# A change to a kernel

A Trainium2 kernel in Tile. Each change is traced through the code before it is run; then its result is given, and at the end why.

## The inputs

From the reference program:

~~~python
D_MODEL = 1024
BATCH = 1
SEQ = 1024
DEPTH = 1
EPS = 1e-6
A_WIDTH = 768
A_GROUPS = 4
A_GROUP_DIM = A_WIDTH // A_GROUPS
CHUNK = 128
B_PATTERNS = ((128, 1), (512, 4), (2048, 16))
B_GROUPS = len(B_PATTERNS)
B_HEADS_PER_GROUP = 4
B_HEADS = B_GROUPS * B_HEADS_PER_GROUP
B_HEAD_DIM = 64
B_QKV_WIDTH = B_HEADS * B_HEAD_DIM
B_OUT_WIDTH = B_HEADS_PER_GROUP * B_HEAD_DIM
BLOCK = 128
MEM_LEN = 256
M_HEADS = 4
M_HEAD_DIM = 128
M_WIDTH = M_HEADS * M_HEAD_DIM
N_BRANCHES = 3
REL_BUCKETS = 32
REL_MAX_DISTANCE = 2048
IN_SIZES = (A_WIDTH, A_WIDTH, A_WIDTH,
            B_QKV_WIDTH, B_QKV_WIDTH, B_QKV_WIDTH, B_OUT_WIDTH,
            M_WIDTH, M_WIDTH,
            N_BRANCHES * D_MODEL)
IN_TOTAL = sum(IN_SIZES)
kernel_name = "hybrid_sgu_dilated_memory_block"
_first_inputs = setup_inputs
_narrow_inputs = setup_inputs
~~~

The reference program's inputs, by name, type and shape:

~~~text
x: float32 [1, 1024, 1024]
mem: float32 [1, 256, 1024]
norm_w: float32 [1024]
w_in: float32 [1024, 8960]
gate_b: float32 [3, 1024]
a_v_norm_w: float32 [768]
a_v_norm_b: float32 [768]
a_spatial_w: float32 [4, 128, 128]
a_spatial_b: float32 [4, 128]
b_q_norm_w: float32 [64]
b_k_norm_w: float32 [64]
rel_bias: float32 [32, 12]
mem_norm_w: float32 [1024]
m_w_kv: float32 [1024, 1024]
m_q_norm_w: float32 [128]
m_k_norm_w: float32 [128]
proj_a: float32 [768, 1024]
proj_b: float32 [256, 1024]
proj_m: float32 [512, 1024]
w_out: float32 [1024, 1024]
~~~

## The kernel

This version passes the check below. Parts that the changes do not touch are left out, as marked.

~~~python
import math
from collections import deque
from contextlib import ExitStack
import numpy as np
import concourse.bass as bass
import concourse.tile as tile
from concourse import mybir
from concourse.masks import make_identity
from concourse._compat import with_exitstack
F32 = mybir.dt.float32
F32R = mybir.dt.float32r
I32 = mybir.dt.int32
AF = mybir.ActivationFunctionType
ALU = mybir.AluOpType
AX = mybir.AxisListType
PSUM = bass.MemoryType.PSUM
DRAM = bass.MemoryType.DRAM
P = 128
D = 1024
S = 1024
KT = D // P
EPS = 1e-6
NEG = -1e30
DIL = (1, 4, 16)
MEM = 256
AW = 768
PW = 384
WW = 512
PAIRS = 21
WARM = 17
LAGS = (0, 2, 4, 6, 7)
MLAGS = (0, 1, 2, 4, 6, 8)
CLAGS = (0, 1, 2, 4)
MSTART = 9
CSTART = 22
CLATE = 30
@with_exitstack
def hybrid_block(
# ... lines 39 to 42 left out
    memT: bass.AP,
    w_mq: bass.AP,
    w_kv: bass.AP,
    w_n: bass.AP,
# ... lines 47 to 58 left out
):
    nc = tc.nc
    V, A, G, T = nc.vector, nc.scalar, nc.gpsimd, nc.tensor
    const = ctx.enter_context(tc.tile_pool(name="const", bufs=1))
    small = ctx.enter_context(tc.tile_pool(name="small", bufs=3))
    wpool = ctx.enter_context(tc.tile_pool(name="wpool", bufs=1))
    ps = ctx.enter_context(tc.tile_pool(name="ps", bufs=2, space=PSUM))
    dram = ctx.enter_context(tc.tile_pool(name="dram", bufs=1, space=DRAM))
    hstack = ExitStack()
    hpool = hstack.enter_context(tc.tile_pool(name="hpool", bufs=1))
    rpool = ctx.enter_context(tc.tile_pool(name="rpool", bufs=2, side="right"))
    ident = const.tile([P, P], F32, name="ident")
    make_identity(nc, ident)
    ones = const.tile([P, P], F32, name="ones")
    V.memset(ones, 1.0)
    eps_c = const.tile([P, 1], F32, name="eps_c")
    V.memset(eps_c, EPS)
    warm = const.tile([P, 1], F32, name="warm")
    A.activation(out=warm, in_=eps_c, func=AF.Sqrt)
    colt = const.tile([P, 32], F32, name="colt")
    nw, mw = colt[:, 0:8], colt[:, 8:16]
    lnw, lnb = colt[:, 20:26], colt[:, 26:32]
    wk, wmq, wmk = colt[:, 17:18], colt[:, 18:19], colt[:, 19:20]
    wq8 = const.tile([P, 1], F32, name="wq8")
    gb = const.tile([P, 24], F32, name="gb")
    def load_consts():
        nc.sync.dma_start(out=colt, in_=cols)
        V.tensor_single_scalar(out=wq8, in_=colt[:, 16:17], scalar=0.125, op=ALU.mult)
        nc.sync.dma_start(out=gb, in_=gate_b)
        V.tensor_single_scalar(out=gb, in_=gb, scalar=0.5, op=ALU.mult)
    idle = ps.tile([P, 512], F32, name="idle", tag="sc")
    for _ in range(WARM):
        T.matmul(idle[:, :P], lhsT=ones, rhs=ones, start=True, stop=True)
    HH = hpool.tile([P, 3, 4, 512], F32R, name="HH")
    HL = hpool.tile([P, 3, 4, 512], F32R, name="HL")
    h12 = [rpool.tile([P, 4, 512], F32R, name=f"h12{c}", tag="r") for c in "hl"]
    def hx(k, j):
        t = slice(j % 4 * P, j % 4 * P + P)
        if k < 4 and j >= 4:
            return h12[0][:, k, t], h12[1][:, k, t]
        b = k // 4 + j // 4
        return HH[:, b, k % 4, t], HL[:, b, k % 4, t]
    pages = []
    def page(shape, name, dtype=F32, tag="pg", **kw):
        return pages[-1].tile(shape, dtype, name=name, tag=tag, **kw)
    def rsqrt(a, n, scale):
        V.tensor_scalar(out=a, in0=a, scalar1=scale, scalar2=EPS, op0=ALU.mult, op1=ALU.add)
        y = small.tile([P, 32], F32, name="rs_y", tag="rs_y", bufs=2)[:, :n]
        t = small.tile([P, 32], F32, name="rs_t", tag="rs_t", bufs=2)[:, :n]
        V.tensor_single_scalar(out=y.bitcast(I32), in_=a.bitcast(I32), scalar=1, op=ALU.logical_shift_right)
        V.tensor_scalar(out=y.bitcast(I32), in0=y.bitcast(I32), scalar1=-1.0,
                        scalar2=float(0x5F3759DF), op0=ALU.mult, op1=ALU.add)
        for it in range(3):
            V.tensor_tensor(out=t, in0=y, in1=y, op=ALU.mult)
            V.tensor_tensor(out=t, in0=t, in1=a, op=ALU.mult)
            V.tensor_scalar(out=t, in0=t, scalar1=-0.5, scalar2=1.5, op0=ALU.mult, op1=ALU.add)
            V.tensor_tensor(out=a if it == 2 else y, in0=y, in1=t, op=ALU.mult)
    def split(hi, lo, y, eng=None):
        A.copy(out=hi, in_=y)
        (eng or V).tensor_tensor(out=lo, in0=y, in1=hi.bitcast(F32), op=ALU.subtract)
    def raw(src, n, name):
        st = wpool.tile([P, WW], F32, name=f"ws_{name}", tag="ws", bufs=4)[:, :n]
        nc.sync.dma_start(out=st, in_=src)
        return st
    def parts(st, n, name, eng=None):
        hi = wpool.tile([P, WW], F32R, name=f"wh_{name}", tag="wh", bufs=9)[:, :n]
        lo = wpool.tile([P, WW], F32R, name=f"wl_{name}", tag="wl", bufs=9)[:, :n]
        split(hi, lo, st, eng)
        return hi, lo
    def piece(src, n, name):
        return parts(raw(src, n, name), n, name)
    def block(src, n, name):
        return [piece(src[:, k * n:(k + 1) * n], n, f"{name}_{k}") for k in range(KT)]
    def mm3(o, ah, al, bh, bl, first, last):
        T.matmul(o, lhsT=ah, rhs=bh, start=first, stop=False)
        T.matmul(o, lhsT=ah, rhs=bl, start=False, stop=False)
        T.matmul(o, lhsT=al, rhs=bh, start=False, stop=last)
    def load_cols(src, cw, name):
        n = cw // P
        kp = KT // n
        xs = []
        for i in range(n):
            xp = page([P, kp, cw], f"xs_{name}{i}")
            nc.sync.dma_start(out=xp, in_=src[:, i * kp * cw:(i + 1) * kp * cw].rearrange("p (k t) -> p k t", t=cw))
            xs.append(xp)
        return xs
    def squares(xs, cw, name, eng, levels=1):
        kp = KT // len(xs)
        kq = 512 // cw
        sqs = []
        for k in range(0, KT, kq):
            sq = wpool.tile([P, kq, cw], F32, name=f"xq_{name}{k}", tag="ws", bufs=4)
            A.activation(out=sq, in_=xs[k // kp][:, k % kp:k % kp + kq, :], func=AF.Square)
            sqs.append(sq)
        for _ in range(levels):
            h = len(sqs) // 2
            if h == 0:
                break
            for i in range(h):
                eng.tensor_tensor(out=sqs[i], in0=sqs[i], in1=sqs[h + i], op=ALU.add)
            sqs = sqs[:h]
        return [sq[:, k, :] for sq in sqs for k in range(kq)]
    def sum_squares(sqs, cw, name):
        pt = ps.tile([P, 512], F32, name=f"np_{name}", tag="tr")[:, :cw]
        for k, sq in enumerate(sqs):
            T.matmul(pt, lhsT=ones, rhs=sq, start=k == 0, stop=k == len(sqs) - 1)
        return pt
    def normalize(xs, pt, wcol, dst, cw, name, **kw):
        kp = KT // (cw // P)
        rs = page([P, 256], f"rs_{name}", **kw)[:, :cw]
        A.activation(out=rs, in_=pt, func=AF.Sqrt, scale=1.0 / D, bias=eps_c)
        V.reciprocal(out=rs, in_=rs)
        for k0 in range(0, KT, 4):
            xp, q = xs[k0 // kp], k0 % kp
            for k in range(4):
                V.scalar_tensor_tensor(out=xp[:, q + k, :], in0=xp[:, q + k, :], scalar=wcol[:, k0 + k:k0 + k + 1],
                                       in1=rs, op0=ALU.mult, op1=ALU.mult)
            for hi, lo, xv in dst(k0, xp[:, q:q + 4, :]):
                split(hi, lo, xv)
    class Unit:
        pass
    scr_q = dram.tile([S, 512], F32, name="scr_q")
    mss = const.tile([P, 32], F32, name="mss")
    cstack = ExitStack()
    cpool = cstack.enter_context(tc.tile_pool(name="cpool", bufs=1, side="right"))
    th_ = [cpool.tile([P, 4, 512], F32R, name=f"th{w}") for w in range(4)]
    tl_ = [cpool.tile([P, 4, 512], F32R, name=f"tl{w}") for w in range(4)]
    qstack, xstack = ExitStack(), ExitStack()
    qpool = qstack.enter_context(tc.tile_pool(name="qpool", bufs=2))
    pages.append(xstack.enter_context(tc.tile_pool(name="xpool", bufs=6, side="right")))
    widths = (128, 128, 256, 256, 256)
    xcs = []
    def load_x(i):
        o = sum(widths[:i]) * KT
        xcs.append(load_cols(xT[:, o:o + widths[i] * KT], widths[i], f"x{i}"))
    sq_ = {}
    def square_x(i):
        sq_[i] = squares(xcs[i], widths[i], f"x{i}", G if i in (2, 3) else V, int(i > 1))
    sm_ = {}
    def sum_x(i):
        sm_[i] = sum_squares(sq_[i], widths[i], f"x{i}")
    def norm_x(i):
        def dst(k0, xv):
            if i < 2:
                if i == 1 and k0 == 0:
                    return [(h12[0][:, :, 0:P], h12[1][:, :, 0:P], xv)]
                return [(HH[:, k0 // 4 + i, :, 0:P], HL[:, k0 // 4 + i, :, 0:P], xv)]
            cs = slice((i - 1) * P, i * P)
            if k0 == 0:
                return [(HH[:, 0, :, cs], HL[:, 0, :, cs], xv[:, :, 0:P]),
                        (h12[0][:, :, cs], h12[1][:, :, cs], xv[:, :, P:2 * P])]
            return [tuple(h[:, 1:3, :, cs].rearrange("p b k t -> p k b t") for h in (HH, HL))
                    + (xv.rearrange("p k (b t) -> p k b t", b=2),)]
        normalize(xcs[i], sm_[i], nw, dst, widths[i], f"x{i}", tag="rs", bufs=2)
    def sums(a):
        if a == 0:
            b11, b21, b12, b22 = (xcs[i][0][:, k:k + 4, :] for i in (0, 1) for k in (0, 4))
        else:
            b11, b12, b21, b22 = (xcs[a + 1][i][:, :, t:t + P] for i in (0, 1) for t in (0, P))
        eng = G if a < 3 else V
        eng.tensor_tensor(out=b11, in0=b12, in1=b11, op=ALU.subtract)
        eng.tensor_tensor(out=b12, in0=b22, in1=b12, op=ALU.subtract)
        eng.tensor_tensor(out=b22, in0=b22, in1=b11, op=ALU.subtract)
        eng.tensor_tensor(out=b21, in0=b21, in1=b22, op=ALU.subtract)
        cs = slice(a * P, (a + 1) * P)
        for w, b in enumerate((b11, b22, b12, b21)):
            split(th_[w][:, :, cs], tl_[w][:, :, cs], b)
    def proj_mq(j, between=None):
        pt = ps.tile([P, 512], F32, name=f"pq_{j}", tag="pj", bufs=4)
        for k in range(KT):
            if k == 5 and between is not None:
                sum_x(between)
            ah, al = hx(k, j)
            mm3(pt, ah, al, wq_[k][0], wq_[k][1], k == 0, k == KT - 1)
        n = qpool.tile([P, 512], F32, name=f"qnat{j}", tag="qn")
        jk = qpool.tile([P, P], F32, name=f"qjk{j}", tag="jk")
        A.copy(out=n, in_=pt)
        for hd in range(4):
            A.activation(out=jk, in_=pt[:, hd * P:(hd + 1) * P], func=AF.Square,
                         accum_out=mss[:, 4 * j + hd:4 * j + hd + 1])
        A.dma_start(out=scr_q[j * P:(j + 1) * P, :], in_=n)
    load_x(0)
    load_consts()
    wraw = [raw(w_mq[:, k * 512:(k + 1) * 512], 512, f"mq{k}") for k in range(4)]
    load_x(1)
    square_x(0)
    wq_ = [parts(wraw[k], 512, f"mq{k}") for k in range(3)]
    sum_x(0)
    norm_x(0)
    wq_.append(parts(wraw[3], 512, "mq3"))
    square_x(1)
    for k in range(4, 8):
        wq_.append(parts(raw(w_mq[:, k * 512:(k + 1) * 512], 512, f"mq{k}"), 512, f"mq{k}", G if k >= 6 else V))
    load_x(2)
    load_x(3)
    sum_x(1)
    square_x(2)
    norm_x(1)
    proj_mq(0, between=2)
    norm_x(2)
    square_x(3)
    sums(0)
    proj_mq(4, between=3)
    norm_x(3)
    load_x(4)
    sums(1)
    square_x(4)
    proj_mq(1, between=4)
    norm_x(4)
    proj_mq(5)
    sums(2)
    proj_mq(2)
    sums(3)
    pages.pop()
    xstack.close()
    proj_mq(6)
    proj_mq(3)
    proj_mq(7)
    qstack.close()
    def prepare_left(load, extra, ready):
        w = {}
        def loads(*blocks):
            for b in blocks:
                w[b] = load((11, 21, 22, 12).index(b))
        def sums():
            w["s"] = extra()
            V.tensor_tensor(out=w["s"], in0=w[21], in1=w[22], op=ALU.add)
            V.tensor_tensor(out=w[21], in0=w[11], in1=w[21], op=ALU.subtract)
            V.tensor_tensor(out=w[11], in0=w["s"], in1=w[11], op=ALU.subtract)
        def last():
            V.tensor_tensor(out=w[12], in0=w[12], in1=w[11], op=ALU.subtract)
        return {"load": lambda: loads(11, 12, 21, 22), "11": lambda: loads(11), "12": lambda: loads(12),
                "2": lambda: loads(21, 22), "sums": sums, "last": last,
                1: lambda: ready(w[11], 1), 2: lambda: ready(w[12], 2), 3: lambda: ready(w[12], 3), 4: lambda: ready(w[22], 4), 5: lambda: ready(w["s"], 5),
                6: lambda: ready(w[11], 6), 7: lambda: ready(w[21], 7)}
    scr_qk = [dram.tile([S, 512], F32, name=f"scr_qk{g}") for g in range(3)]
    scr_v = [dram.tile([S, 256], F32, name=f"scr_v{g}") for g in range(3)]
    scr_off = dram.tile([P, 6 * P], F32, name="scr_off")
    scr_sw = dram.tile([P, 4 * P], F32, name="scr_sw")
    scr_av = dram.tile([S, AW], F32, name="scr_av")
    naturals = [[(scr_qk[g], 256 * c, "n") for c in range(2)] for g in (2, 1, 0)]
    naturals += [[(scr_v[0], 0, ""), (scr_v[1], 0, "")], [(scr_v[2], 0, ""), (scr_av, 0, "a")],
                 [(scr_av, 256, "a"), (scr_av, 512, "a")]]
    avs = const.tile([P, 2 * KT], F32, name="avs")
    scr_us = [dram.tile([P, S], F32, name=f"scr_us{i}") for i in range(6)]
    scr_zm = dram.tile([4, P, S], F32, name="scr_zm")
    scr_zb = dram.tile([2, P, S], F32, name="scr_zb")
    scr_g = [[dram.tile([P, S], F32, name=f"scr_g{br}{dt}") for dt in range(KT)] for br in range(3)]
    pairs = ([("u", i) for i in range(6)] + [("m", i) for i in range(2)] + [("b", 0)]
             + [("g", br, dt) for br in (1, 2, 0) for dt in range(0, KT, 2)])
    h11, h21, h22 = ((HH[:, b], HL[:, b]) for b in range(3))
    rights = [h11, h21, (th_[1], tl_[1]), (th_[2], tl_[2]), (th_[0], tl_[0]), (th_[3], tl_[3]), h22]
    prepared = deque()
    steps = deque()
    def take(n, limit=6):
        while steps and len(prepared) + steps[0][0] <= max(n, limit):
            steps.popleft()[1]()
        return [prepared.popleft() for _ in range(n)]
    def ready(name):
        return lambda st, q: prepared.append(parts(st, 512, f"{name}_{q}"))
    ahead = []
    def add_steps(ps_):
        def step(*keys):
            def run():
                for key in keys:
                    for p in ahead[nxt] if isinstance(key, tuple) and nxt < len(ahead) else ps_:
                        if not isinstance(key, tuple):
                            p[key]()
                        elif nxt < len(ahead):
                            for k in key if len(ahead[nxt]) == 2 else ("load",) * (key == ("2",)):
                                p[k]()
            return run
        n = len(ps_)
        ahead.append(ps_)
        nxt = len(ahead)
        steps.extend((n, step(*keys)) for keys in ((1,), (2,), ("sums", 6), (7, ("11",)), (5,), (4, ("12",)),
                                                   ("last", 3, ("2",))))
    tstack = ExitStack()
    tp = tstack.enter_context(tc.tile_pool(name="tp", bufs=1, side="right"))
    def load_raw(src, odd, name):
        if not odd:
            return raw(src, 512, name)
        st = tp.tile([P, 512], F32, name=f"wr_{name}", tag="wr", bufs=4)
        nc.sync.dma_start(out=st, in_=src)
        return st
    def prep_pair(i):
        add_steps([prepare_left(lambda q: load_raw(w_t[i][:, q * 512:(q + 1) * 512], i % 2, f"t{i}{q}"),
                                lambda: tp.tile([P, 512], F32, name=f"s1_{i}", tag="s1"), ready(f"t{i}"))])
    def prep_natural(b):
        add_steps([prepare_left(lambda q, kh=kh: load_raw(w_n[b, kh][:, q * 512:(q + 1) * 512], (b + (q in (1, 2))) % 2,
                                                          f"n{b}{kh}{q}"),
                                lambda kh=kh: (npool if kh else tp).tile([P, 512], F32, name=f"s1_n{b}{kh}", tag="s1"),
                                ready(f"n{b}{kh}")) for kh in range(2)])
    def combine_products(q, acc, sl, sa, sab, sc_, add):
        if q == 0:
# ... lines 354 to 367 left out
    def a_parts(i):
        if i % 3 == 1:
            return [(0, 64, i // 3 * 2), (64, P, i // 3 * 2 + 1)]
        return [(0, P, i * P // 192)]
    tab = const.tile([33, 12], F32, name="tab")
    scr_r = [dram.tile([4, PW], F32, name=f"scr_r{g}") for g in range(3)]
    scr_b = [dram.tile([P, 4 * PW], F32, name=f"scr_b{g}") for g in range(3)]
    with tc.tile_pool(name="npool", bufs=1, side="right") as npool:
        bst = npool.tile([P, KT, 3, 6], F32, name="bst")
# ... lines 377 to 384 left out
        def bias_load(g):
            if g == 0:
                V.memset(tab[32:33, :], NEG)
                nc.sync.dma_start(out=tab[0:32, :], in_=rel)
            ohs.append(npool.tile([33, PW], F32, name=f"oh{g}", tag="oh") if g == 2 else
                       npool.tile([P, 512], F32, name=f"oh{g}", tag="sq", bufs=2)[0:33, :PW])
            nc.sync.dma_start(out=ohs[g], in_=onehot[:, g, :])
        def bias_rows(g):
            oh = ohs[g]
            pb = ps.tile([P, 512], F32, name=f"pb{g}", tag="tr")
            T.matmul(pb[0:4, :PW], lhsT=tab[:, 4 * g:4 * g + 4], rhs=oh, start=True, stop=True)
            V.tensor_copy(out=oh[0:4, :], in_=pb[0:4, :PW])
            G.dma_start(out=scr_r[g], in_=oh[0:4, :])
        def bias_spread(g):
            G.dma_start(out=scr_b[g], in_=scr_r[g].rearrange("h c -> (h c)").partition_broadcast(P))
        def spatial_weights():
            sw, bsb = (npool.tile([P, 4, P], F32, name=n, tag="sq", bufs=2) for n in ("sw", "bsb"))
# ... lines 402 to 408 left out
            def half(h):
                prs = ps.tile([P, 512], F32, name=f"prs{h}", tag="tr")
                T.matmul(prs, lhsT=ones, rhs=sw.rearrange("p g t -> p (g t)"), start=True, stop=True)
                off = npool.tile([P, 3, P], F32, name=f"off{h}", tag="oh")
                for i in range(3):
                    for a, b, g in a_parts(i + 3 * h):
                        V.scalar_tensor_tensor(out=off[a:b, i, :], in0=prs[a:b, g * P:(g + 1) * P],
                                               scalar=lnb[a:b, i + 3 * h:i + 3 * h + 1], in1=bsb[a:b, g, :],
                                               op0=ALU.mult, op1=ALU.add)
                A.dma_start(out=scr_off[:, 384 * h:384 * h + 384], in_=off.rearrange("p i t -> p (i t)"))
            return half
        later = deque()
        for b, targets in enumerate(naturals):
            o = [rpool.tile([P, 2, 1024], F32, name=f"on{b}{c}", tag="r") for c in range(2)]
            sa, sab, sc_ = (npool.tile([P, 1024], F32, name=f"ns{c}{b}", tag=f"s{c}") for c in ("a", "ab", "c"))
            ss = small.tile([P, 64], F32, name=f"nss{b}", tag="nss", bufs=2)
            ORD = {0: 0, 3: 1, 2: 2, 1: 3}
            def place(q, o=o):
                return o[ORD[q] // 2][:, ORD[q] % 2, :]
            def store(q, targets=targets, place=place):
                dst, c0, _ = targets[q // 2]
                h = q % 2
                G.dma_start(out=dst[512 * h:512 * h + 512, c0:c0 + 256].rearrange("(j p) c -> p j c", p=P),
                            in_=place(q).rearrange("p (j c) -> p j c", c=256))
            def norm_store(qs, ss, place, store):
                n0 = 16 * ORD[qs[0]]
                rsqrt(ss[:, n0:n0 + 32], 32, 1.0 / 64)
                for q in qs:
                    v = place(q).rearrange("p (a d) -> p a d", d=64)
                    G.tensor_tensor(out=v, in0=v, in1=ss[:, 16 * ORD[q]:16 * ORD[q] + 16].unsqueeze(2)
                                    .to_broadcast([P, 16, 64]), op=ALU.mult)
                    store(q)
            def stats_store(q, c0, place, store):
                for j in range(4):
                    V.bn_stats(out=bst[:, 4 * (q % 2) + j, c0 // 256, :], in_=place(q)[:, 256 * j:256 * j + 256])
                store(q)
            def finish(q, t):
                d = place(q)[:, 512 * t:512 * t + 512]
                _, c0, kind = targets[q // 2]
                if kind == "n":
                    sq = npool.tile([P, 512], F32, name=f"nsq{b}{q}{t}", tag="sq", bufs=2)
                    A.activation(out=sq, in_=d, func=AF.Square)
                    c = 16 * ORD[q] + 8 * t
                    later.append(lambda ss=ss: V.tensor_reduce(out=ss[:, c:c + 8],
                                                               in_=sq.rearrange("p (a d) -> p a d", d=64),
                                                               op=ALU.add, axis=AX.X))
                    if t == 1 and q in (3, 1):
                        later.append(lambda ss=ss, place=place, store=store:
                                     norm_store((0, 3) if q == 3 else (2, 1), ss, place, store))
                elif t == 1:
                    if kind == "a":
                        A.activation(out=place(q), in_=place(q), func=AF.Gelu)
                        later.append(lambda place=place, store=store: stats_store(q, c0, place, store))
                    else:
                        store(q)
            for q in range(7):
                w = take(2)
                rh, rl = rights[q]
                for t in range(2):
                    acc = ps.tile([P, 512], F32, name=f"n{b}_{q}{t}", tag="pj", bufs=4)
# ... lines 469 to 475 left out
                    def add(quarter, psum, s):
                        V.tensor_tensor(out=place(quarter)[:, sl], in0=psum, in1=s, op=ALU.add)
                        finish(quarter, t)
# ... lines 479 to 494 left out
        mv = small.tile([P, KT, 2], F32, name="mv", bufs=1)
        for j in range(KT):
            V.bn_aggr(out=mv[:, j, :], in_=bst[:, j, :, :])
        V.tensor_copy(out=avs[:, :KT], in_=mv[:, :, 1])
        rsqrt(avs[:, :KT], KT, 1.0)
        V.scalar_tensor_tensor(out=avs[:, KT:], in0=mv[:, :, 0], scalar=-1.0, in1=avs[:, :KT],
                               op0=ALU.mult, op1=ALU.mult)
    for k in range(KT):
        steps.append((1, lambda k=k: prepared.append(piece(w_kv[0][:, k * 512:(k + 1) * 512], 512, f"kvk{k}"))))
    with tc.tile_pool(name="ppool", bufs=1, side="right") as pp_:
        def silu2(z, o, name):
            th = pp_.tile([P, 512], F32, name=f"th_{name}", tag="th")
            A.activation(out=th, in_=z, func=AF.Tanh, scale=0.5)
            V.scalar_tensor_tensor(out=o, in0=th, scalar=1.0, in1=z, op0=ALU.add, op1=ALU.mult)
        def finish(kind, o, q, name):
            d = o[q // 2][:, 512 * (q % 2):512 * (q % 2) + 512]
            if kind[0] == "g":
                col = kind[1] * KT + kind[2] + q // 2
                A.activation(out=d, in_=d, func=AF.Tanh, scale=0.5, bias=gb[:, col:col + 1])
            elif kind[0] == "u" and q < 2:
                A.activation(out=d, in_=d, func=AF.Gelu)
            else:
                silu2(d, d, name)
# ... lines 518 to 522 left out
        def mem_load(c):
            xm[c] = pp_.tile([P, KT, P], F32, name=f"xm{c}", tag="o", bufs=3)
            nc.sync.dma_start(out=xm[c], in_=memT[:, c * S:(c + 1) * S].rearrange("p (k t) -> p k t", t=P))
        def mem_squares(c):
            sm[c] = squares([xm[c]], P, f"mem{c}", G)
        def mem_norm(c):
            cs = slice(c * P, (c + 1) * P)
            normalize([xm[c]], sum_squares(sm[c], P, f"mem{c}"), mw,
                      lambda k0, xv: [(mh[:, k0:k0 + 4, cs], ml[:, k0:k0 + 4, cs], xv)], P, f"mem{c}", tag="rs")
# ... lines 532 to 535 left out
        mh, ml = (rpool.tile([P, KT, MEM], F32R, name=f"m{c}", tag="r") for c in "hl")
        for i, kind in enumerate(pairs):
            o = [pp_.tile([P, S], F32, name=f"o{i}{c}", tag="o", bufs=3) for c in range(2)]
            sa, sab, sc_ = (pp_.tile([P, 512], F32, name=f"s{c}{i}", tag=f"s{c}") for c in ("a", "ab", "c"))
            quarter = lambda q: o[q // 2][:, 512 * (q % 2):512 * (q % 2) + 512]
            def add(q, psum, s):
                V.tensor_tensor(out=quarter(q), in0=psum, in1=s, op=ALU.add)
                finish(kind, o, q, f"{i}{q}")
            for q in range(7):
                (lh, ll), = take(1)
                rh, rl = rights[q]
                acc = ps.tile([P, 512], F32, name=f"t{i}_{q}", tag="pj", bufs=4)
# ... lines 548 to 564 left out
    ypool = rstack.enter_context(tc.tile_pool(name="ypool", bufs=13, side="right"))
    pages.append(ypool)
    att = ExitStack()
    ap_ = att.enter_context(tc.tile_pool(name="att", bufs=2, side="right"))
    oscr = {g: dram.tile([S, 264], F32, name=f"oscr{g}") for g in (1, 2)}
    cring = []
    def cb_(j):
        if not cring:
            cring.extend(rpool.tile([P, 2, 3, 264], F32, name=f"cring{i}", tag="r") for i in range(2))
        return cring[j // 2 % 2][:, j % 2]
    queue = deque()
    pace = [0.0, 0.0]
    def spread(slots):
        pace[0], pace[1] = len(queue) / slots, 0.0
    def drain():
        while queue:
            queue.popleft()()
    def pump():
        pace[1] += pace[0]
        while pace[1] > 0.999 and queue:
            queue.popleft()()
            pace[1] -= 1.0
    def schedule(tiles, lags):
        stages = [f() for f in tiles]
        return [[stages[t - lags[q]][q] for q in range(len(lags) - 1, -1, -1) if 0 <= t - lags[q] < len(tiles)]
                for t in range(len(tiles) + lags[-1])]
    def stream(tiles, lags):
        for step in schedule(tiles, lags):
            queue.extend(step)
    def rows(ap, g, j):
        d = DIL[g]
        if d == 1:
            return ap[j * P:(j + 1) * P, :]
        if d == 4:
            r, b = divmod(j, 2)
            return ap[512 * b:512 * (b + 1), :].rearrange("(i r) c -> r i c", r=4)[r]
        return ap.rearrange("(i r) c -> r i c", r=8)[j]
    def load_bias(g):
        b = ap_.tile([P, 4, 256], F32, name=f"bias{g}", tag="bias")
        c0 = 0 if g < 2 else 128
        v = bass.AP(scr_b[g].tensor, scr_b[g].offset + 127 + c0, [[4 * PW - 1, P], [PW, 4], [1, 256 - c0]])
        G.dma_start(out=b[:, :, c0:256], in_=v)
        return b
    def att_b(u, j):
# ... lines 609 to 614 left out
        W = nk * P
        c = Unit()
        def load():
            if j == 0:
                u.bias = load_bias(g)
            c.nat = ap_.tile([P, 512], F32, name=f"nat_{nm}", tag="nat", bufs=3)
            nc.sync.dma_start(out=c.nat, in_=rows(scr_qk[g], g, j))
            v = ap_.tile([P, 256], F32, name=f"v_{nm}", tag="v", bufs=6)
            nc.sync.dma_start(out=v, in_=rows(scr_v[g], g, j))
            u.v.append(v)
        def s0():
            pt = ps.tile([P, 512], F32, name=f"qkt_{nm}", tag="tr")
            for i in range(4):
                T.transpose(pt[:, i * P:(i + 1) * P], c.nat[:, i * P:(i + 1) * P], ident)
            if j % 4 == 0:
                u.prev = getattr(u, "cur", None)
                u.cur = (ap_.tile([P, 2, 512], F32R, name=f"kh_{nm}", tag="kh"),
                         ap_.tile([P, 2, 512], F32R, name=f"kl_{nm}", tag="kl") if split3 else None)
            c.prev, (c.kh, c.kl) = u.prev, u.cur
            qt, kt = pt[:, 0:256], pt[:, 256:512].rearrange("p (h t) -> p h t", h=2)
            c.qh = qh = ap_.tile([P, 256], F32R, name=f"qh_{nm}", tag="qh", bufs=3)
            kh = c.kh[:, :, kc:kc + P]
            if split3:
                c.ql = ap_.tile([P, 256], F32R, name=f"ql_{nm}", tag="ql", bufs=3)
                A.activation(out=qh, in_=qt, func=AF.Copy, scale=wq8)
                A.activation(out=kh, in_=kt, func=AF.Copy, scale=wk)
                V.scalar_tensor_tensor(out=c.ql, in0=qt, scalar=wq8, in1=qh.bitcast(F32),
                                       op0=ALU.mult, op1=ALU.subtract)
                V.scalar_tensor_tensor(out=c.kl[:, :, kc:kc + P], in0=kt, scalar=wk,
                                       in1=kh.bitcast(F32), op0=ALU.mult, op1=ALU.subtract)
            else:
                A.activation(out=qh.bitcast(F32), in_=qt, func=AF.Copy, scale=wq8)
                A.activation(out=kh.bitcast(F32), in_=kt, func=AF.Copy, scale=wk)
        def s1():
            c.pr = pr = ap_.tile([P, 4, 256], F32, name=f"pr_{nm}", tag="pr", bufs=4)
            c.ob = ob = ap_.tile([P, 264], F32, name=f"ob_{nm}", tag="ob", bufs=4)
            ng = small.tile([P, 4], F32, name=f"ng_{nm}", tag="ng")
            scs = []
            banks = [ps.tile([P, 512], F32, name=f"sc_{nm}{e}", tag="pj", bufs=4) for e in range(2)]
# ... lines 654 to 667 left out
            for hp in range(2):
                hs = (2 * hp, 2 * hp + 1)
                for h in hs:
                    V.tensor_tensor_reduce(out=pr[:, h, :W], in0=scs[h], in1=u.bias[:, h, 256 - W:256], op0=ALU.add,
                                           op1=ALU.max, scale=1.0, scalar=-3e38, accum_out=ob[:, 256 + h:257 + h])
                V.tensor_single_scalar(out=ng[:, 2 * hp:2 * hp + 2], in_=ob[:, 256 + 2 * hp:258 + 2 * hp], scalar=-1.0,
                                       op=ALU.mult)
                for h in hs:
                    A.activation(out=pr[:, h, :W], in_=pr[:, h, :W], func=AF.Exp, bias=ng[:, h:h + 1],
                                 accum_out=ob[:, 260 + h:261 + h])
        def s2():
            c.pT = ap_.tile([P, 2, 512], F32, name=f"pT_{nm}", tag="pT", bufs=2)
            for b in range(nk):
                p2 = ps.tile([P, 512], F32, name=f"pt_{nm}{b}", tag="sc")
                for h in range(4):
                    T.transpose(p2[:, h * P:(h + 1) * P], c.pr[:, h, b * P:(b + 1) * P], ident)
                (A.copy if g == 0 or (b + j) % 2 else V.tensor_copy)(out=c.pT[:, b, :], in_=p2)
        def s3():
            po = ps.tile([P, 512], F32, name=f"po_{nm}", tag="tr")
            for h in range(4):
                for b in range(nk):
                    T.matmul(po[:, 64 * h:64 * h + 64], lhsT=c.pT[:, b, h * P:(h + 1) * P],
                             rhs=u.v[j - nk + 1 + b][:, 64 * h:64 * h + 64], start=b == 0, stop=b == nk - 1)
            if g == 0:
                V.tensor_copy(out=cb_(j)[:, 0, 0:256], in_=po[:, :256])
                V.tensor_copy(out=cb_(j)[:, 0, 256:264], in_=c.ob[:, 256:264])
            else:
                V.tensor_copy(out=c.ob[:, 0:256], in_=po[:, :256])
                G.dma_start(out=oscr[g][j * P:(j + 1) * P, :], in_=c.ob)
        return load, s0, s1, s2, s3
    zbs = []
    def load_zb(i):
        zbs.append(page([P, 2, 512], f"zb{i}"))
        nc.sync.dma_start(out=zbs[i], in_=scr_zb[:, :, 512 * i:512 * i + 512].rearrange("c p t -> p c t"))
    def combine(j):
        c = Unit()
        def load():
            c.cb = cb = cb_(j)
            v1 = oscr[1].rearrange("(r i) c -> i r c", r=4)
            v2 = oscr[2].rearrange("(r i) c -> i r c", r=8)
            nc.sync.dma_start(out=cb[:, 1, :], in_=v1[32 * j:32 * j + 32])
            nc.sync.dma_start(out=cb[:, 2, :], in_=v2[16 * j:16 * j + 16])
            if j == 0:
                load_zb(0)
        def weights():
            cb = c.cb
            mx = small.tile([P, 4], F32, name=f"mx{j}", tag="mx")
            c.ew = ew = small.tile([P, 3, 4], F32, name=f"ew{j}", tag="ew")
            dn = small.tile([P, 3, 4], F32, name=f"dn{j}", tag="dn")
            V.tensor_tensor(out=mx, in0=cb[:, 0, 256:260], in1=cb[:, 1, 256:260], op=ALU.max)
            V.tensor_tensor(out=mx, in0=mx, in1=cb[:, 2, 256:260], op=ALU.max)
            V.tensor_tensor(out=ew, in0=cb[:, :, 256:260], in1=mx.unsqueeze(1).to_broadcast([P, 3, 4]),
                            op=ALU.subtract)
            A.activation(out=ew, in_=ew, func=AF.Exp)
            V.tensor_tensor(out=dn, in0=ew, in1=cb[:, :, 260:264], op=ALU.mult)
            V.tensor_tensor(out=mx, in0=dn[:, 0], in1=dn[:, 1], op=ALU.add)
            V.tensor_tensor(out=mx, in0=mx, in1=dn[:, 2], op=ALU.add)
            V.reciprocal(out=mx, in_=mx)
            V.tensor_tensor(out=ew, in0=ew, in1=mx.unsqueeze(1).to_broadcast([P, 3, 4]), op=ALU.mult)
        def sums():
            cb = c.cb
            for g in range(3):
                o4 = cb[:, g, 0:256].rearrange("p (h d) -> p h d", d=64)
                (V if g else G).tensor_tensor(out=o4, in0=o4, in1=c.ew[:, g].unsqueeze(2).to_broadcast([P, 4, 64]),
                                              op=ALU.mult)
            ys = cb[:, 0, 0:256]
            V.tensor_tensor(out=ys, in0=ys, in1=cb[:, 1, 0:256], op=ALU.add)
            V.tensor_tensor(out=ys, in0=ys, in1=cb[:, 2, 0:256], op=ALU.add)
        def turn():
            pt = ps.tile([P, 512], F32, name=f"yt{j}", tag="tr")
            for hp in range(2):
                T.transpose(pt[:, hp * P:(hp + 1) * P], c.cb[:, 0, hp * P:(hp + 1) * P], ident)
            if j % 4 == 0:
                yb.append([page([P, 2, 512], f"yb{j}{d}", F32R) for d in "hl"])
            t = slice(j % 4 * P, j % 4 * P + P)
            y = c.cb[:, 1, 0:256].rearrange("p (c t) -> p c t", t=P)
            V.scalar_tensor_tensor(out=y, in0=zbs[j // 4][:, :, t], scalar=0.5,
                                   in1=pt[:, :256].rearrange("p (c t) -> p c t", t=P), op0=ALU.mult, op1=ALU.mult)
            split(yb[j // 4][0][:, :, t], yb[j // 4][1][:, :, t], y)
            if j == 3:
                load_zb(1)
        return load, weights, sums, turn
    MSC = 1.0 / math.sqrt(128.0)
    um = Unit()
    ym, yb = [], []
    def kv_m():
        ss = small.tile([P, 64], F32, name="kss", tag="nss", bufs=2)
        nat = []
        um.kh = ap_.tile([P, 4, 256], F32R, name="mkh", tag="mkh", bufs=1)
        um.kl = ap_.tile([P, 4, 256], F32R, name="mkl", tag="mkl", bufs=1)
        def project(w, b, name):
            pt = ps.tile([P, 512], F32, name=f"{name}{b}", tag="pj", bufs=4)
            for k in range(KT):
                c = slice(b * P, (b + 1) * P)
                mm3(pt, mh[:, k, c], ml[:, k, c], w[k][0], w[k][1], k == 0, k == KT - 1)
                pump()
            return pt
        def turn(b):
            pt = ps.tile([P, 512], F32, name=f"kt_{b}", tag="tr")
            for h in range(4):
                T.transpose(pt[:, h * P:(h + 1) * P], nat[b][:, h * P:(h + 1) * P], ident)
            p3 = pt.rearrange("p (h t) -> p h t", t=P)
            o = um.kh[:, :, b * P:(b + 1) * P]
            A.activation(out=o, in_=p3, func=AF.Copy, scale=wmk)
            V.scalar_tensor_tensor(out=um.kl[:, :, b * P:(b + 1) * P], in0=p3, scalar=wmk,
                                   in1=o.bitcast(F32), op0=ALU.mult, op1=ALU.subtract)
        w = take(KT, KT)
        for b in range(2):
            pt = project(w, b, "pk")
            n = ap_.tile([P, 512], F32, name=f"knat{b}", tag="nat", bufs=3)
            sq = ap_.tile([P, 512], F32, name=f"ksq{b}", tag="yt", bufs=1)
            A.activation(out=sq, in_=pt, func=AF.Square)
            V.tensor_copy(out=n, in_=pt)
            V.tensor_reduce(out=ss[:, 4 * b:4 * b + 4], in_=sq.rearrange("p (a b) -> p a b", b=P), op=ALU.add, axis=AX.X)
            nat.append(n)
        rsqrt(ss[:, :8], 8, 1.0 / 128)
# ... lines 784 to 788 left out
        for b in range(2):
            pt = project(w, b, "pv")
            v = ap_.tile([P, 512], F32, name=f"mv_{b}", tag="mv")
            V.tensor_copy(out=v, in_=pt)
            um.v.append(v)
            turn(b)
    def att_m(j):
        nm = f"m{j}"
        c = Unit()
        def pl():
            c.nat = ap_.tile([P, 512], F32, name=f"mnat_{j}", tag="nat", bufs=3)
            nc.sync.dma_start(out=c.nat, in_=scr_q[j * P:(j + 1) * P, :])
        def pn():
            n3 = c.nat.rearrange("p (a b) -> p a b", b=P)
            G.tensor_tensor(out=n3, in0=n3, in1=mss[:, 4 * j:4 * j + 4].unsqueeze(2).to_broadcast([P, 4, P]), op=ALU.mult)
        def s0():
            pt = ps.tile([P, 512], F32, name=f"qt_{nm}", tag="tr")
            for h in range(4):
                T.transpose(pt[:, h * P:(h + 1) * P], c.nat[:, h * P:(h + 1) * P], ident)
            c.qh, c.ql = (wpool.tile([P, WW], F32R, name=f"q{d}_{nm}", tag="ws", bufs=4) for d in "hl")
            A.activation(out=c.qh, in_=pt, func=AF.Copy, scale=wmq)
            V.scalar_tensor_tensor(out=c.ql, in0=pt, scalar=wmq, in1=c.qh.bitcast(F32),
                                   op0=ALU.mult, op1=ALU.subtract)
        def s1():
            c.pr = [wpool.tile([P, 2, 256], F32, name=f"pr_{nm}{hp}", tag="wh", bufs=9) for hp in range(2)]
            st = small.tile([P, 8], F32, name=f"st_{nm}", tag="st")
            for hp in range(2):
                sc = ps.tile([P, 2, 256], F32, name=f"sc_{nm}{hp}", tag="pj", bufs=4)
                for e in range(2):
                    h = 2 * hp + e
                    r = slice(h * P, (h + 1) * P)
                    mm3(sc[:, e, :], c.qh[:, r], c.ql[:, r], um.kh[:, h, :], um.kl[:, h, :], True, True)
                V.tensor_reduce(out=st[:, 2 * hp:2 * hp + 2], in_=sc, op=ALU.max, axis=AX.X)
                V.tensor_single_scalar(out=st[:, 2 * hp:2 * hp + 2], in_=st[:, 2 * hp:2 * hp + 2], scalar=-MSC,
                                       op=ALU.mult)
                for e in range(2):
                    h = 2 * hp + e
                    A.activation(out=c.pr[hp][:, e, :], in_=sc[:, e, :], func=AF.Exp, bias=st[:, h:h + 1], scale=MSC,
                                 accum_out=st[:, 4 + h:5 + h])
                s = st[:, 4 + 2 * hp:6 + 2 * hp]
                V.reciprocal(out=s, in_=s)
                G.tensor_tensor(out=c.pr[hp], in0=c.pr[hp], in1=s.unsqueeze(2).to_broadcast([P, 2, 256]), op=ALU.mult)
        def s2():
            c.z = ap_.tile([P, 4, P], F32, name=f"zm{j}", tag="z")
            nc.sync.dma_start(out=c.z, in_=scr_zm[:, :, j * P:(j + 1) * P].rearrange("c p t -> p c t"))
            c.pT = [wpool.tile([P, WW], F32, name=f"pT_{nm}{b}", tag="wl", bufs=9) for b in range(2)]
            for b in range(2):
                p2 = ps.tile([P, 512], F32, name=f"pt_{nm}{b}", tag="sc")
                for h in range(4):
                    T.transpose(p2[:, h * P:(h + 1) * P], c.pr[h // 2][:, h % 2, b * P:(b + 1) * P], ident)
                A.copy(out=c.pT[b], in_=p2)
        def s3():
            po = ps.tile([P, 512], F32, name=f"po_{nm}", tag="tr")
# ... lines 842 to 848 left out
            y = ap_.tile([P, 4, P], F32, name=f"ymt{j}", tag="yt", bufs=1)
# ... lines 850 to 855 left out
    for g in range(3):
        u = Unit()
        u.g, u.v = g, []
        ug.append(u)
    rsqrt(mss, 32, 1.0 / 128)
    bs = schedule([(lambda g=g, j=j: att_b(ug[g], j)) for g in (2, 1, 0) for j in range(8)], LAGS)
    for t in range(MSTART):
# ... lines 863 to 880 left out
    t2 = rstack.enter_context(tc.tile_pool(name="t2", bufs=6, side="right"))
    VV = []
    def load_v(i):
        VV.append(t2.tile([P, KT, P], F32, name=f"VV{i}", tag="pg"))
        nc.sync.dma_start(out=VV[i], in_=scr_av[:, i * P:(i + 1) * P].rearrange("(j p) c -> p j c", p=P))
# ... lines 886 to 888 left out
    tm = ctx.enter_context(tc.tile_pool(name="tm", bufs=1))
    astack = ExitStack()
    t1 = astack.enter_context(tc.tile_pool(name="t1", bufs=1))
    def p1(shape, name, tag, bufs, pool=None, dtype=F32):
        return (pool or t1).tile(shape, dtype, name=name, tag=tag, bufs=bufs)
    merged = [p1([P, S], f"merged{dt}", "mg", 8, tm) for dt in range(KT)]
    def load_gates(i):
        t = slice(512 * i, 512 * i + 512)
        for dt in range(KT):
            nc.sync.dma_start(out=merged[dt][:, t], in_=scr_g[1][dt][:, t])
# ... lines 899 to 907 left out
    def gates_b():
        w = []
        for i in range(2):
            t = slice(512 * i, 512 * i + 512)
            for dt in range(KT):
                while len(w) < min(dt + 3, KT):
                    w.append(piece(w_pb[len(w)], 2 * P, f"p1{len(w)}"))
                pp = ps.tile([P, 512], F32, name=f"pp1{dt}{i}", tag="pj", bufs=4)
# ... lines 916 to 925 left out
    def gates(br, wp, nk, ys, order=tuple(range(KT)), done=None):
        ahead = deque()
        def prepare(dt):
            tg = p1([P, S], f"tg{br}{dt}", "tg", 3, tm)
            nc.sync.dma_start(out=tg, in_=scr_g[br][dt])
            wk_ = []
            for k0 in range(0, nk, 4):
                n = min(4, nk - k0)
                ph, pl = piece(wp[dt][:, k0 * P:(k0 + n) * P], n * P, f"p{br}{dt}{k0}")
                wk_ += [(ph[:, c * P:(c + 1) * P], pl[:, c * P:(c + 1) * P]) for c in range(n)]
            ahead.append((tg, wk_))
        prepare(order[0])
        for n, dt in enumerate(order):
# ... lines 939 to 941 left out
            for i in ((1, 0) if (br, dt) == (0, 7) else (0, 1)):
                t = slice(512 * i, 512 * i + 512)
                pp = ps.tile([P, 512], F32, name=f"pp{br}{dt}{i}", tag="pj", bufs=4)
# ... lines 945 to 950 left out
                (V if (br, dt) == (0, 7) else G).tensor_tensor(out=m, in0=m, in1=tg[:, t], op=ALU.add)
            if done is not None:
                done(dt)
    yav = []
    def vhat(i):
        for j in range(8):
            A.activation(out=VV[i][:, j, :], in_=VV[i][:, j, :], func=AF.Identity, scale=avs[:, j:j + 1],
                         bias=avs[:, KT + j:KT + j + 1])
    def spatial(i):
        c = Unit()
        def load():
            c.us = p1([P, S], f"us{i}", "us", 3)
            nc.sync.dma_start(out=c.us, in_=scr_us[i])
        def half(h):
            if h == 0:
                if i < 2:
                    y = rpool.tile([P, 2, S], F32R, name=f"ya{i}", tag="r")
                    yav.append((y[:, 0, :], y[:, 1, :]))
                else:
                    yav.append(tuple((t2 if i + (d == "l") < 4 else ypool).tile([P, S], F32R, name=f"ya{d}{i}", tag="pg")
# ... lines 971 to 973 left out
            pm = ps.tile([P, 512], F32, name=f"mx{i}{h}", tag="sc")
# ... lines 975 to 987 left out
    def spatial_steps():
        for i in range(3, 6):
            queue.append(lambda i=i: load_v(i))
        stream([(lambda i=i: spatial(i)) for i in range(6)], (0, 1, 2, 3))
        spread(60)
# ... lines 993 to 996 left out
    tq = ctx.enter_context(tc.tile_pool(name="tq", bufs=1))
    pg = lambda pool: lambda n: pool.tile([P, 2, 512], F32R, name=n, tag="pg")
    mg = lambda n: p1([P, 2, 512], n, "mg", 8, tm, F32R)
    rp = []
    def half_r(n):
        if len(rp) % 2 == 0:
            rp.append(rpool.tile([P, 2, 2, 512], F32R, name=n, tag="r"))
            return rp[-1][:, 0]
        rp.append(rp[-1])
        return rp[-1][:, 1]
# ... lines 1007 to 1011 left out
    PORDER = (1, 5, 3, 2, 6, 7, 4)
    left_o = {}
    osteps = {}
    def half_split(y, name):
        t = places.pop(0)(name)
        A.activation(out=t[:, 0, :], in_=y, func=AF.Copy, scale=0.5)
        V.scalar_tensor_tensor(out=t[:, 1, :], in0=y, scalar=0.5, in1=t[:, 0, :].bitcast(F32),
                               op0=ALU.mult, op1=ALU.subtract)
        return t
    def right_sums(dt):
        if dt < 4:
            return
        k = dt - 4
        b11, b12 = merged[k][:, 0:512], merged[k][:, 512:S]
        b21, b22 = merged[dt][:, 0:512], merged[dt][:, 512:S]
        eng = G if k < 3 else V
        right_o[1, k] = half_split(b11, f"ro1{k}")
        eng.tensor_tensor(out=b11, in0=b12, in1=b11, op=ALU.subtract)
        right_o[5, k] = half_split(b11, f"ro5{k}")
        right_o[3, k] = half_split(b22, f"ro3{k}")
        right_o[2, k] = half_split(b21, f"ro2{k}")
        eng.tensor_tensor(out=b12, in0=b22, in1=b12, op=ALU.subtract)
        eng.tensor_tensor(out=b22, in0=b22, in1=b11, op=ALU.subtract)
        eng.tensor_tensor(out=b21, in0=b21, in1=b22, op=ALU.subtract)
        late.extend(((6, k, b22), (7, k, b12), (4, k, b21)))
        if k < 2:
            right_late(3)
    def right_late(n):
        for _ in range(n):
            q, k, b = late.popleft()
            right_o[q, k] = half_split(b, f"ro{q}{k}")
    def left_o_steps(c, kh):
        def load(q):
            src = w_o[c, kh][:, q * 512:(q + 1) * 512]
            if kh == 0:
                return raw(src, 512, f"o{c}{kh}{q}")
            st = p1([P, 512], f"wr_o{c}{kh}{q}", "wr", 4, tq)
            nc.sync.dma_start(out=st, in_=src)
            return st
        def ready(st, q):
            n = 2 * PORDER.index(q) + kh
            if n < 9:
                left_o[q, kh] = parts(st, 512, f"o{c}{kh}{q}")
            else:
                t = spare[n - 9](f"wo{c}{kh}{q}")
                split(t[:, 0, :], t[:, 1, :], st)
                left_o[q, kh] = (t[:, 0, :], t[:, 1, :])
        return prepare_left(load, lambda: p1([P, 512], f"so{c}{kh}", "s1", 2, tq), ready)
    def next_steps(c, n):
        for p in osteps[c]:
            for key in ((1,), ("sums", 5), (2, "last", 3), (), (6,), (7,), (4,))[n]:
                p[key]()
    def begin(c):
        osteps[c] = [left_o_steps(c, kh) for kh in range(2)]
        for p in osteps[c]:
            p["load"]()
        next_steps(c, 0)
    def merged_done(dt):
        right_sums(dt)
        if dt == 3:
            begin(0)
            next_steps(0, 1)
# ... lines 1074 to 1078 left out
    tiles = {}
    done = 3
    for c, j, n in jobs:
# ... lines 1082 to 1097 left out
        acc = ps.tile([P, 512], F32, name=f"po{c}{j}{q}", **(dict(tag="sc") if q in (2, 3) else dict(tag="pj", bufs=4)))[:, :256]
# ... lines 1099 to 1107 left out
        def vadd(o, b=acc):
            V.tensor_tensor(out=o, in0=b, in1=o, op=ALU.add)
        def gadd(o, b):
            G.tensor_tensor(out=o, in0=o, in1=b, op=ALU.add)
        def store(h, a=0, b=512):
            nc.sync.dma_start(out=out[512 * h + j * P:512 * h + (j + 1) * P, 512 * c + a:512 * c + b], in_=xr[:, h, a:b])
# ... lines 1114 to 1155 left out
def _tiles(w):
    n = w.shape[1]
    return np.ascontiguousarray(w.reshape(-1, P, n).transpose(1, 0, 2).reshape(P, -1))
def kernel(**inputs):
# ... lines 1160 to 1164 left out
    w = i["w_in"]
    au, av, az, bq, bk, bv, bz, mq, mz, gt = np.split(
        w, np.cumsum([768, 768, 768, 768, 768, 768, 256, 512, 512]).tolist(), axis=1)
    kv = i["m_w_kv"]
    w_kv = np.stack([_tiles(kv[:, :512]), _tiles(kv[:, 512:])])
# ... lines 1170 to 1183 left out
    col = lambda a: a.reshape(-1, P).T
    twice = lambda a: np.concatenate([a, a])[:, None]
    cols = np.concatenate([col(i["norm_w"]), col(i["mem_norm_w"]), twice(i["b_q_norm_w"]), twice(i["b_k_norm_w"]),
                           i["m_q_norm_w"][:, None], i["m_k_norm_w"][:, None],
                           col(i["a_v_norm_w"]), col(i["a_v_norm_b"])], 1)
    xt, mt = i["x"][0].T, i["mem"][0].T
    arrays = {
        "xT": np.concatenate([_tiles(t) for t in [xt[:, 0:128], xt[:, 512:640]] + [
            np.concatenate([xt[:, a:a + 128], xt[:, a + 512:a + 640]], 1) for a in (128, 256, 384)]], 1),
        "x": i["x"][0], "memT": np.concatenate([_tiles(mt[:, :128]), _tiles(mt[:, 128:])], 1),
        "w_mq": _tiles(mq), "w_kv": w_kv, "w_n": w_n, "w_t": w_t,
        "w_pm": pj(i["proj_m"]), "w_pb": pj(i["proj_b"]), "w_pa": pj(i["proj_a"]), "w_o": w_o,
        "cols": cols, "gate_b": col(i["gate_b"].reshape(-1)),
# ... lines 1197 to 1201 left out
    for name, a in arrays.items():
        a = np.ascontiguousarray(a)
        feeds[f"in_{name}"] = a
        args.append(nc.dram_tensor(f"in_{name}", a.shape, _mybir.dt.from_np(a.dtype), kind="ExternalInput").ap())
    args.append(nc.dram_tensor("out_0", (S, D), _mybir.dt.float32, kind="ExternalOutput").ap())
    with _tile.TileContext(nc) as tc:
        hybrid_block(tc, *args)
    r = _run(nc, [feeds], core_ids=[0])
    return r.results[0]["out_0"].reshape(1, S, D)
~~~

## The check

Each version is built for the chip and then run in the instruction-level simulator with its race detector on. The run must end, and the outputs must be finite and agree with the reference within bounds. A version can fail by a data race, a semaphore race, a deadlock, NaN or inf, wrong values, a read of memory that it has not written, or a refusal by the build. The simulator fills memory that was never written with NaN and refuses most reads of bytes that still belong to an earlier tile. Tile gives a tile its slot at its first write; tiles of one tag take their slots in the order in which the code first writes them, while other ready work may be reordered; a deadlock over slots is found when the kernel is built.

## Change 1, to the kernel above

~~~diff
--- before.py
+++ after.py
@@ -142,13 +142,14 @@
             nc.sync.dma_start(out=xp, in_=src[:, i * kp * cw:(i + 1) * kp * cw].rearrange("p (k t) -> p k t", t=cw))
             xs.append(xp)
         return xs
+    last = [None]
     def squares(xs, cw, name, eng, levels=1):
         kp = KT // len(xs)
         kq = 512 // cw
         sqs = []
         for k in range(0, KT, kq):
             sq = wpool.tile([P, kq, cw], F32, name=f"xq_{name}{k}", tag="ws", bufs=4)
-            A.activation(out=sq, in_=xs[k // kp][:, k % kp:k % kp + kq, :], func=AF.Square)
+            last[0] = A.activation(out=sq, in_=xs[k // kp][:, k % kp:k % kp + kq, :], func=AF.Square)
             sqs.append(sq)
         for _ in range(levels):
             h = len(sqs) // 2
@@ -193,7 +194,7 @@
         xcs.append(load_cols(xT[:, o:o + widths[i] * KT], widths[i], f"x{i}"))
     sq_ = {}
     def square_x(i):
-        sq_[i] = squares(xcs[i], widths[i], f"x{i}", G if i in (2, 3) else V, int(i > 1))
+        sq_[i] = squares(xcs[i], widths[i], f"x{i}", V, int(i > 2))
     sm_ = {}
     def sum_x(i):
         sm_[i] = sum_squares(sq_[i], widths[i], f"x{i}")
@@ -215,11 +216,10 @@
             b11, b21, b12, b22 = (xcs[i][0][:, k:k + 4, :] for i in (0, 1) for k in (0, 4))
         else:
             b11, b12, b21, b22 = (xcs[a + 1][i][:, :, t:t + P] for i in (0, 1) for t in (0, P))
-        eng = G if a < 3 else V
-        eng.tensor_tensor(out=b11, in0=b12, in1=b11, op=ALU.subtract)
-        eng.tensor_tensor(out=b12, in0=b22, in1=b12, op=ALU.subtract)
-        eng.tensor_tensor(out=b22, in0=b22, in1=b11, op=ALU.subtract)
-        eng.tensor_tensor(out=b21, in0=b21, in1=b22, op=ALU.subtract)
+        V.tensor_tensor(out=b11, in0=b12, in1=b11, op=ALU.subtract)
+        V.tensor_tensor(out=b12, in0=b22, in1=b12, op=ALU.subtract)
+        V.tensor_tensor(out=b22, in0=b22, in1=b11, op=ALU.subtract)
+        V.tensor_tensor(out=b21, in0=b21, in1=b22, op=ALU.subtract)
         cs = slice(a * P, (a + 1) * P)
         for w, b in enumerate((b11, b22, b12, b21)):
             split(th_[w][:, :, cs], tl_[w][:, :, cs], b)
@@ -231,48 +231,47 @@
             ah, al = hx(k, j)
             mm3(pt, ah, al, wq_[k][0], wq_[k][1], k == 0, k == KT - 1)
         n = qpool.tile([P, 512], F32, name=f"qnat{j}", tag="qn")
-        jk = qpool.tile([P, P], F32, name=f"qjk{j}", tag="jk")
+        jk = qpool.tile([P, 512], F32, name=f"qjk{j}", tag="jk", bufs=1)
         A.copy(out=n, in_=pt)
-        for hd in range(4):
-            A.activation(out=jk, in_=pt[:, hd * P:(hd + 1) * P], func=AF.Square,
-                         accum_out=mss[:, 4 * j + hd:4 * j + hd + 1])
+        A.activation(out=jk, in_=pt, func=AF.Square)
+        V.tensor_reduce(out=mss[:, 4 * j:4 * j + 4], in_=jk.rearrange("p (a d) -> p a d", d=P), op=ALU.add, axis=AX.X)
         A.dma_start(out=scr_q[j * P:(j + 1) * P, :], in_=n)
     load_x(0)
     load_consts()
     wraw = [raw(w_mq[:, k * 512:(k + 1) * 512], 512, f"mq{k}") for k in range(4)]
     load_x(1)
     square_x(0)
-    wq_ = [parts(wraw[k], 512, f"mq{k}") for k in range(3)]
     sum_x(0)
+    with tc.issue_after(last[0].ins):
+        wq_ = [parts(wraw[k], 512, f"mq{k}") for k in range(4)]
     norm_x(0)
-    wq_.append(parts(wraw[3], 512, "mq3"))
     square_x(1)
+    sum_x(1)
     for k in range(4, 8):
-        wq_.append(parts(raw(w_mq[:, k * 512:(k + 1) * 512], 512, f"mq{k}"), 512, f"mq{k}", G if k >= 6 else V))
+        wq_.append(parts(raw(w_mq[:, k * 512:(k + 1) * 512], 512, f"mq{k}"), 512, f"mq{k}"))
     load_x(2)
     load_x(3)
-    sum_x(1)
+    norm_x(1)
     square_x(2)
-    norm_x(1)
     proj_mq(0, between=2)
     norm_x(2)
     square_x(3)
-    sums(0)
     proj_mq(4, between=3)
     norm_x(3)
+    sums(0)
     load_x(4)
+    proj_mq(1)
+    square_x(4)
     sums(1)
-    square_x(4)
-    proj_mq(1, between=4)
+    proj_mq(5)
+    proj_mq(2, between=4)
     norm_x(4)
-    proj_mq(5)
+    proj_mq(6)
     sums(2)
-    proj_mq(2)
+    proj_mq(3)
     sums(3)
     pages.pop()
     xstack.close()
-    proj_mq(6)
-    proj_mq(3)
     proj_mq(7)
     qstack.close()
     def prepare_left(load, extra, ready):
~~~

### Trace

1. Hunks, in the diff's order.
 - `last = [None]` and `last[0] = A.activation(...)` in `squares`: keeps the handle of the newest Square. No new buffer; its output is an `xq_` tile, tag `ws`, bufs=4, in `wpool`.
 - `square_x`: the folding engine becomes V and `levels` becomes `int(i > 2)`, so x2 is no longer folded. Tag `ws`.
 - `sums`: all four subtractions go to V. They touch `xcs` pages, tag `pg`, bufs=6.
 - `proj_mq`: `jk` becomes [P, 512] with bufs=1; four accumulating Squares become one Square and one `V.tensor_reduce` into `mss[:, 4j:4j+4]`.
 - Top-level order: `sum_x(0)` before `parts`; four `parts` calls inside `tc.issue_after(last[0].ins)`; `sum_x(1)` before the raws 4..7; G dropped for k>=6; `sums` and `proj_mq` calls reordered; `proj_mq(6)` and `proj_mq(3)` now traced before `xstack.close()`.

2. The handle. `squares(xs, cw, ...)` for x0 has cw=128, so kq = 512 // 128 = 4, and `range(0, 8, 4)` gives two trips, k=0 and k=4. The tiles are `xq_x00` and `xq_x04`. After `square_x(0)`, `last[0]` is the Square that writes `xq_x04`, on the scalar engine. `levels` is 0 for i=0, so no fold follows. The parameter `last` of `mm3` and the inner function `last` of `prepare_left` are local names and do not disturb the list. The handle is set before `last[0].ins` is read, which closes the question of a None.

3. The slots of tag `ws`. The top level traces `load_x(0)` (tag `pg`), `load_consts()` (const tiles), then `wraw = [raw(...) for k in range(4)]`. Each `raw` makes a tile with `tag="ws", bufs=4` and writes it by `nc.sync.dma_start(out=st, in_=src)`. No earlier line first-writes a `ws` tile. In order:
 - `ws_mq0` takes slot 0, `ws_mq1` slot 1, `ws_mq2` slot 2, `ws_mq3` slot 3.
 - the fifth is `xq_x00`, first written by the Square at k=0. All four slots are occupied.
 - the sixth is `xq_x04`, first written by the Square at k=4.
 Tiles of one tag are first written in code order, so the Squares cannot overtake the four weight loads. Each needs a weight tile to be released first.

4. What releases a weight tile? Its accessors are the DMA and then, through `parts`, `split`: `A.copy(out=hi, in_=y)` and `(eng or V).tensor_tensor(out=lo, in0=y, ...)`. Both read `ws_mq{k}`. The tile is held until both are done. No other line reads `wraw[k]`, and no other line frees a `ws` slot before the Squares of x0: `sum_x(0)` frees `xq_` tiles only after they exist.

5. How does the old order get through this? There `square_x(0)` is also traced before `parts(wraw[0])`. But the copies of `parts(wraw[0])` and `parts(wraw[1])` depend only on their DMAs and on free `wh` and `wl` slots (9 each). They are ready work and may be moved ahead of the waiting Squares. Once `ws_mq0` and `ws_mq1` are read, two slots come free and the Squares run. The passage therefore rests on the freedom to reorder on the scalar engine.

6. What does `with tc.issue_after(last[0].ins)` do to that freedom? It gives every instruction traced in the block on the handle's engine an ordering edge behind the handle. The handle's engine is the scalar engine, and each `A.copy` in `split` is on it. So all four copies, k=0..3, must be issued after the Square that writes `xq_x04`. The `V.tensor_tensor` of each `split` gets no such edge, but it reads `hi`, which the copy writes, so it follows as well.

7. Following the waits round:
 - Square k=4 into `xq_x04` waits for a `ws` slot; it is the sixth tile on four slots, so at least one weight tile must have been released.
 - releasing any of `ws_mq0`..`ws_mq3` needs that tile's `A.copy`.
 - every one of those copies is ordered behind Square k=4.
 The cycle is closed. Could the Square at k=0 break it? It too needs one release, so it does not run either. Could the edge being NoSync help? It only removes a semaphore; the order on the queue stays, and a queue cannot issue the copy before a Square that has no slot. The scheduler reaches a state with nothing ready that frees `ws`, and a deadlock over slots is found when the kernel is built. This holds on every schedule.

8. The remaining places. The x2 squares without folding: cw=256, kq=2, so k=0, 2, 4, 6 gives four `ws` tiles, exactly the four slots. `sum_x(2)` at k==5 of `proj_mq(0)` reads all four through eight matmuls, and those need `ones`, the tiles and a PSUM slot of tag `tr`, which the Sqrt of `norm_x(0)` frees, so they release without a circle. The raws 4..7 precede them and are freed by their own `parts`, which lie outside the block.

9. `proj_mq`: `jk` is written whole by the Square from one PSUM bank and read as [P, 4, 128] by the reduce along X into [P, 4]. The eight calls j=0..7 write `mss` columns 0..31, all 32, before `rsqrt(mss, 32, ...)`. With one slot the next Square waits for the previous reduce, which depends on nothing later. All fp32, legal for V.

10. Order of `hx` reads. `proj_mq(1)` and `proj_mq(5)` need columns P:2P, written by `norm_x(2)`; `proj_mq(2)` and `proj_mq(6)` need those of `norm_x(3)`; `proj_mq(3)` and `proj_mq(7)` follow `norm_x(4)`. Each norm is traced earlier, so the true dependences are drawn. `sums(0)` comes after `norm_x(1)` and before `load_x(4)`, whose two pages are the seventh and eighth of tag `pg` and reuse the x0 and x1 slots; its subtractions and splits are what free them. `sums(3)` reads `xcs[4]` after `norm_x(4)`. These hold.

11. Weighing. One fault was found and it needs no particular timing: the ordering edge puts the only readers that free `ws` behind a writer that waits for `ws`. The build should stop with a scheduling deadlock before any value is computed.

Verdict before the run: it deadlocks (chance of passing: 4 in 100).

### Result

The version deadlocked.

~~~text
DeadlockException: Deadlock detected!
Tile xq_x00_146 (needed by I-147, InstActivation from kernel.py::152) is waiting for a slot of tag 'ws' of pool 'wpool' (bufs=4); all of that tag's slots are held by ws_mq0_136, ws_mq1_138, ws_mq2_140, ws_mq3_142.
Tile xs_x40_390 (needed by I-391, InstDMACopy from kernel.py::142) is waiting for a slot of tag 'pg' of pool 'xpool' (bufs=6); all of that tag's slots are held by xs_x00_130, xs_x10_144, xs_x20_227, xs_x21_229, xs_x30_231, xs_x31_233.
If the tiles on a line above must be live at the same time, raise bufs= for their tag or give some of them another tag.
  line 1206, in kernel: with _tile.TileContext(nc) as tc:
~~~

## Trying a fix

Step 7 found this circle: xq_x00_146, written by I-147, finds all four 'ws' slots (bufs=4) held by ws_mq0_136 to ws_mq3_142. The xs_x40_390 line is its consequence. A repair must trace x0's two Squares before two weight loads, leaving every copy behind them.

~~~diff
--- before.py
+++ after.py
@@ -239,7 +239,8 @@
     load_x(0)
     load_consts()
-    wraw = [raw(w_mq[:, k * 512:(k + 1) * 512], 512, f"mq{k}") for k in range(4)]
+    wraw = [raw(w_mq[:, k * 512:(k + 1) * 512], 512, f"mq{k}") for k in range(2)]
     load_x(1)
     square_x(0)
+    wraw += [raw(w_mq[:, k * 512:(k + 1) * 512], 512, f"mq{k}") for k in range(2, 4)]
     sum_x(0)
     with tc.issue_after(last[0].ins):
~~~

Weights 0 and 1 and both x0 Squares now take the four slots, so the edge's source can run. Weights 2 and 3 wait for copies or for the matmuls of sum_x(0), neither of which needs them. No buffer grows beyond the change's own jk, which adds 1 KiB per partition to a nearly full SBUF. The 'pg' wait should clear through sums(0). A space refusal or another hidden circle remains the risk. Chance of passing: 88 in 100.

The patched version passed the check.

The run confirms that the circle is gone and that the "pg" wait went with it; the patched version was not run on a chip. The patch cures the fault for the check and keeps all four copies behind the Squares. It gives up the early loads of weights 2 and 3, which now wait for a slot. "A repair must" is too strong: tracing the first two `parts` calls before the block would also open the circle.

## Why change 1 failed

The rule is the Tile slot order together with the edge that `issue_after` adds: a writer waiting for a slot may not be the instruction behind which every reader that frees such a slot is ordered. In the passing kernel the same four loads precede the Squares, but no edge held the copies back, so they could run first.

On a chip. The build stops while the instructions are being ordered, so no program exists and nothing reaches a chip.

The trace in hindsight. Steps 3, 6 and 7 decided it, and they hold. Step 10 counts the pages rightly: x0 and x1 have one each, x2 and x3 two each, so the two of `load_x(4)` are the seventh and eighth of tag `pg`. The result bears out step 7 on the NoSync edge. The failing version never ran what steps 8 to 10 describe; the patched version ran it and passed, though no run tested those hunks alone. None of these steps leaned on left-out lines.

To carry over. When a change adds `tc.issue_after` around instructions that release tiles, check whether the instruction they are placed behind, or anything that it must wait for, needs a slot that only those instructions can free, and count the slots already held at that point.
